# A change to a kernel

A Trainium2 kernel in raw Bass. Each change is traced through the code before it is run; then its result is given, and at the end why.

## The inputs

From the reference program:

~~~python
D_MODEL = 1024
BATCH = 1
SEQ = 128
DEPTH = 2
DEC_BATCH = 1
DEC_SEQ = 512
PAST_LEN = 256
GRID_W = 64
Q_BLOCK = 128
ROPE_THETA = 10000.0
EPS = 1e-6
N_MOD = 6
HEAD_DIM = 64
MIX_W = D_MODEL
MLA_HEADS = 6
MLA_NOPE = 32
MLA_ROPE = 32
MLA_V = 64
KV_RANK = 128
GQA_HEADS = 6
GQA_KV_HEADS = 2
GQA_GROUP = GQA_HEADS // GQA_KV_HEADS
DIFF_HEADS = 4
DIFF_QK = 32
DIFF_V = 64
MLA_W = MLA_HEADS * MLA_V
GQA_W = GQA_HEADS * HEAD_DIM
DIFF_W = DIFF_HEADS * DIFF_V
IN_SIZES = (MLA_HEADS * (MLA_NOPE + MLA_ROPE), KV_RANK, MLA_ROPE,
            GQA_HEADS * HEAD_DIM, GQA_KV_HEADS * HEAD_DIM, GQA_KV_HEADS * HEAD_DIM,
            DIFF_HEADS * 2 * DIFF_QK, DIFF_HEADS * 2 * DIFF_QK, DIFF_HEADS * DIFF_V)
IN_COLS = sum(IN_SIZES)
N_GROUPS = 4
EXPERTS_PER_GROUP = 4
N_EXPERTS = N_GROUPS * EXPERTS_PER_GROUP
TOP_K = 2
D_FF_EXPERT = 256
kernel_name = 'hybrid_diffusion_prefix_trunk_step'
~~~

The reference program's inputs, by name, type and shape:

~~~text
x_prompt: float32 [1, 128, 1024]
x_sample: float32 [1, 512, 1024]
c: float32 [1, 1024]
cache_mla_ckv: float32 [1, 2, 256, 128]
cache_mla_krope: float32 [1, 2, 256, 32]
cache_gqa_k: float32 [1, 2, 256, 2, 64]
cache_gqa_v: float32 [1, 2, 256, 2, 64]
cache_diff_k: float32 [1, 2, 256, 4, 2, 32]
cache_diff_v: float32 [1, 2, 256, 4, 64]
c_ctx: float32 [1024]
norm1_g: float32 [2, 1024]
norm2_g: float32 [2, 1024]
w_mod: float32 [2, 1024, 6144]
b_mod: float32 [2, 6144]
w_in: float32 [2, 1024, 1952]
mla_kv_norm_g: float32 [2, 128]
mla_w_uk: float32 [2, 128, 6, 32]
mla_w_uv: float32 [2, 128, 6, 64]
gqa_q_norm_g: float32 [2, 64]
gqa_k_norm_g: float32 [2, 64]
diff_lambda: float32 [2, 4, 32]
diff_norm_g: float32 [2, 64]
w_out: float32 [2, 1024, 1024]
moe_w_group: float32 [2, 1024, 4]
moe_b_group: float32 [2, 4]
moe_w_router: float32 [2, 1024, 16]
moe_b_router: float32 [2, 16]
moe_w_gate: float32 [2, 16, 1024, 256]
moe_w_up: float32 [2, 16, 1024, 256]
moe_w_down: float32 [2, 16, 256, 1024]
final_norm_g: float32 [1024]
~~~

## The kernel

This version passes the check below. Parts that the changes do not touch are left out, as marked.

~~~python
from contextlib import ExitStack, nullcontext
import numpy as np
import concourse.bass as bass
# ... lines 4 to 9 stand in the diff
P = 128
D = 1024
KC = D // P
DEPTH = 2
T_CTX, T_LAT, PAST = 128, 512, 256
NT = (T_CTX + T_LAT) // P
# ... lines 16 to 21 left out
NE, NGRP, EPG = 16, 4, 4
# ... lines 23 to 25 left out
N_ET = ((N_PAIR + NE * HALF) // HALF - 1 + 1) // 2
N_HALF = 2 * N_ET
# ... lines 28 to 34 left out
NU = 2 + NT
KCOL = [0, 128, 768, 256, 384, 512, 640]
SEEN = [0, 1, 3, 4, 5, 6]
KEYS = NU * P
# ... lines 39 to 55 left out
RING = 4
# ... lines 57 to 64 left out
LATE = (3, 2, 0, 1)
# ... lines 66 to 68 left out
def step_tables():
    at = [LATE[x % RING] for x in range(NE)] + [0]
# ... lines 71 to 97 left out
def trunk(nc, a, o):
    def scratch(name, shape, dt=F32):
        return nc.dram_tensor(name, shape, dt).ap()
    mod_rows = scratch("mod_rows", (DEPTH, 2, 6 * D))
    h_rows = scratch("h_rows", (NT * P, D))
    y_rows = scratch("y_rows", (N_SLOT, D))
    ctx = ExitStack()
    with ctx:
        def sb(name, cols, dt=F32):
            return ctx.enter_context(nc.sbuf_tensor(name, [P, cols], dt))
        def sem(name):
            return ctx.enter_context(nc.semaphore(name))
        x = sb("x", NT * D)
        hT_region = sb("hT_region", KC * NT * P)
        ring = sb("ring", RING * 4096)
        arena = sb("arena", 6 * KEYS + NU * 768 + NT * D)
        qT = sb("qT", 2 * D)
        work = sb("work", 3072)
        k_tok = sb("k_tok", 2 * 640)
# ... lines 117 to 123 stand in the diff
        kn_g = sb("kn_g", 64)
        df_col = sb("df_col", 1)
# ... lines 126 to 146 left out
        lt = sb("lt", NT * NT)
        rout_w = sb("rout_w", 2 * NT)
        tok_id = sb("tok_id", NT)
        lane = sb("lane", P)
        lane_w = sb("lane_w", 64)
        slots_i = sb("slots_i", 2 * NT, I32)
        idx = sb("idx", N_ET, I32)
        experts_i = sb("experts_i", EI_USED + 1, I32)
        ps = ctx.enter_context(nc.psum_tensor("ps", [P, 8, 512], F32))
        x_t = [x[:, t * D:(t + 1) * D] for t in range(NT)]
        hT = hT_region[:].rearrange("p (c n) -> p c n", c=KC)
        slot = [ring[:, s * 4096:(s + 1) * 4096] for s in range(RING)]
        kT = arena[:, 0:6 * KEYS].rearrange("p (j n) -> p j n", j=6)
        V0 = 6 * KEYS
        V = arena[:, V0:V0 + NU * 768].rearrange("p (u n) -> p u n", u=NU)
        Q0 = V0 + NU * 768
        q_tok = [arena[:, Q0 + t * D:Q0 + (t + 1) * D] for t in range(NT)]
        gate1c, gate1l = arena[:, 1024:2048], arena[:, 0:1024]
        b2b = arena[:, 2048:4096].rearrange("p (k n) -> p k n", k=2)
        gate2c = qT[:, 0:D]
        gain_f = arena[:, 0:1024]
        gain_b = q_tok[4]
        a2b = arena[:, Q0 + 2 * D:Q0 + 4 * D].rearrange("p (k n) -> p k n", k=2)
        DN0 = 4096
        y_out = [arena[:, 13312 + 1024 * s:13312 + 1024 * (s + 1)] for s in range(2)]
        hg = [hT_region[:, 1024 * s:1024 * (s + 1)] for s in range(2)]
        hgT = [hT_region[:, 2048 + 1024 * s:2048 + 1024 * (s + 1)].rearrange("p (c n) -> p c n", c=KC)
               for s in range(2)]
        y_in = [[v[:, 1024 * k:1024 * (k + 1)] for k in range(2)]
                for v in (hT_region[:, 0:2048], hT_region[:, 2048:4096], arena[:, V0 + 4 * 768:V0 + 4 * 768 + 2048],
                          arena[:, Q0 + D:Q0 + 3 * D], arena[:, Q0 + 3 * D:Q0 + 5 * D])]
        xn = [work[:, 1024 * s:1024 * (s + 1)] for s in range(2)]
        rope_c = work[:, 2048:2560]
        rope_s = work[:, 2560:3072]
        pr = [[ring[:, 3 * 4096 + 768 * (2 * s + k):3 * 4096 + 768 * (2 * s + k + 1)] for k in range(2)]
              for s in range(2)] + [[ring[:, 4 * 4096 - 1024:4 * 4096 - 256], q_tok[0][:, 0:768]]]
        prT = [work[:, 1536 * s:1536 * (s + 1)] for s in range(2)]
# ... lines 184 to 186 left out
        oT = hT
        h2T = work[:, 0:1024].rearrange("p (c n) -> p c n", c=KC)
        h2 = work[:, 1024:2048]
        xo_tmp = work[:, 2048:2432]
        logits = work[:, 2944:3044].rearrange("p (t n) -> p t n", t=NT)
        sig = [work[:, 256 * s:256 * (s + 1)] for s in range(2)]
        hid = [work[:, 512 + 256 * s:512 + 256 * (s + 1)] for s in range(2)]
        hidT = [work[:, 1024 + 256 * s:1024 + 256 * (s + 1)].rearrange("p (c n) -> p c n", c=2)
# ... lines 195 to 205 left out
        k64 = small[:, 140:150]
        iota_t = lane[:, 0:N_HALF]
        two = lane[:, 0:N_HALF:2]
        k_view = [k_tok[:, 640 * s:640 * (s + 1)] for s in range(2)]
        gate2l = modrow[:, 0:D]
        def mod_rows_of(j):
            if j < MOD_FIRST:
                r = 32 * (j // 2)
                return [modrow[r:r + 2, 512 * (j % 2) + 256 * h:512 * (j % 2) + 256 * (h + 1)] for h in range(2)]
            r, c = (64, 0)[j // 4 - 1], 256 * (j % 4)
# ... lines 216 to 222 left out
        def mod_cols(j):
            return slice(0, 128) if j < MOD_LAT else slice(384, 512)
# ... lines 225 to 248 left out
        s_yin = [sem(f"s_yin{t}") for t in range(NT)]
# ... lines 250 to 262 left out
        hT_evac = sem("hT_evac")
# ... lines 264 to 302 left out
        lg_ready = sem("lg_ready")
        r_sub = sem("r_sub")
# ... lines 305 to 310 stand in the diff
        idx_ready = sem("idx_ready")
        experts_ready = sem("experts_ready")
# ... lines 313 to 323 left out
        y1_ready = sem("y1_ready")
# ... lines 325 to 351 left out
        def y_copy_a(act, l, i):
            with if_used(act, i):
                act.wait_ge(dn_done[l], i + 1)
                y_buffer_free(act, l, i)
                act.activation(y_out[i % 2][:, 512:1024], ps[:, 6, :], ACT.Copy).then_inc(y_evac_a[l], 1)
# ... lines 357 to 372 left out
        def rt(n, base=work):
            v = base[:, RT[0]:RT[0] + n]
            RT[0] += n
            return v
        def v3(v, n):
            return v.rearrange("p (t n) -> p t n", n=n)
        def v4(v):
            return v.rearrange("p (t g e) -> p t g e", t=NT, g=NGRP)
        r_gm, r_gs, r_gex, r_gtop = rt(5), rt(20), rt(20), rt(5)
# ... lines 382 to 398 stand in the diff
                sp.dma_start(cond[:, k * KC:(k + 1) * KC], src.rearrange("(p c) -> p c", c=KC)).then_inc(s_cond, 16)
            def slot_free(g):
# ... lines 401 to 425 left out
            def down_of(l, e):
                if e >= RING:
                    sp.wait_ge(dn_done[l], steps_of(l, e - RING))
                at = DN0 + 2048 * LATE[e % RING]
# ... lines 430 to 433 left out
            for g, (kind, l, i, at) in enumerate(USES):
# ... lines 435 to 458 left out
                if kind == "in" and i < 2 and l >= 1:
                    sp.wait_ge(s_yin[i], l * 32)
                if USE_BEFORE[g] is not None:
                    slot_free(g)
                if kind == "out":
                    c0, c1 = WO_COLS[i]
                    wo, dst = a["w_out"][l], to[:, 0:KC * (c1 - c0)].rearrange("p (c n) -> p c n", c=KC)
                    for rows, p0, c_ in ((wo[0:384], 0, 0), (wo[384:576], 0, 3), (wo[576:768], 64, 3),
# ... lines 467 to 469 left out
                        sp.dma_start(dst[p0:p0 + np_, c_:c_ + nc_, :],
                                     rows.rearrange("(c p) n -> p c n", p=np_)[:, :, c0:c1]
                                     ).then_inc(w_landed[at], 16)
                    continue
                name, (c0, c1) = {"mod": ("w_mod", (i * 512, (i + 1) * 512)), "in": ("w_in", BLK[min(i, 3)])}[kind]
                sp.dma_start(to[:, 0:KC * (c1 - c0)].rearrange("p (c n) -> p c n", c=KC),
                             a[name][l].rearrange("(p c) n -> p c n", c=KC)[:, :, c0:c1]
                             ).then_inc(w_landed[at], 16)
        @block.gpsimd
        def _(pool):
            dma = pool.dma_start
# ... lines 481 to 486 stand in the diff
            pool.memset(inv9[:, 0:1], 1.0 / RANK)
            pool.memset(inv9[:, 1:9], 1.0 / 64)
# ... lines 489 to 492 left out
            pool.iota(tok_id[:], pattern=[[P, NT]], base=0, channel_multiplier=1,
                      allow_small_or_imprecise_dtypes=True)
            pool.iota(lane[:], pattern=[[1, P]], base=0, channel_multiplier=0,
# ... lines 496 to 500 left out
            pool.affine_select(out=tri[:], in_=tri[:], compare_op=ALU.is_gt, fill=0.0, base=0,
                               pattern=[[1, P]], channel_multiplier=-1)
            pool.affine_select(out=lt[:], in_=lt[:], compare_op=ALU.is_gt, fill=0.0, base=0,
# ... lines 504 to 575 left out
            for l in range(DEPTH):
# ... lines 577 to 584 left out
                if l == 0:
                    dma(y_rows[MIN_ET * P:, :].rearrange("(i p) n -> p i n", p=P),
                        x_t[0].unsqueeze(1).to_broadcast([P, N_ET - MIN_ET, D])).then_inc(s_fill, 16)
# ... lines 588 to 609 left out
                for t in range(NT - 1):
# ... lines 611 to 615 left out
                    if t == 3:
                        pool.wait_ge(qt_done, l * 2 * NT + 10)
                        dma(gain_b, row_b(a["norm2_g"][l], D)).then_inc(s_bcast, 16)
                pool.wait_ge(s_done, (l + 1) * NS)
                pool.wait_ge(s_ctxout, l * 96 + 96)
                dma(gate1c, row_b(mod_rows[l, 0, 2 * D:3 * D], D)).then_inc(s_gate1, 16)
                dma(gate1l, row_b(mod_rows[l, 1, 2 * D:3 * D], D)).then_inc(s_gate1, 16)
# ... lines 623 to 626 left out
                dma(gate2c, row_b(mod_rows[l, 0, 5 * D:6 * D], D)).then_inc(s_gate2, 16)
# ... lines 628 to 633 left out
                pool.wait_ge(idx_ready, l + 1)
# ... lines 635 to 642 left out
                for i in range(N_ET):
# ... lines 644 to 656 left out
                    if i == 1:
                        if l + 1 < DEPTH:
                            pool.wait_ge(modT_done, 2 * l + 4)
                        dma(gate2l, row_b(mod_rows[l, 1, 5 * D:6 * D], D)).then_inc(s_gate2, 16)
                        if l + 1 == DEPTH:
                            dma(gain_f, row_b(a["final_norm_g"], D)).then_inc(s_final, 16)
# ... lines 663 to 669 left out
                for t in range(NT):
                    for k in range(2):
# ... lines 672 to 674 left out
                        ).then_inc(s_yin[t], 16)
# ... lines 676 to 692 left out
        def _(act):
            act.wait_ge(s_cond, 32)
            act.activation(cond_e[:], cond[:], ACT.Exp, scale=-1.0).then_inc(c_e, 1)
# ... lines 696 to 702 left out
            def norm1_sums(l, t):
                if l >= 1:
                    act.wait_ge(x_ready, (l - 1) * NT + t + 1)
                elif t == 0:
                    act.wait_ge(s_x0, 16)
                else:
                    act.wait_ge(s_setup_dma, 16)
                if t >= 2:
                    act.wait_ge(hT_done, l * 2 * NT + 2 * (t - 1))
                act.activation(xn[t % 2], x_t[t], ACT.Square, scale=D ** -0.5,
                               accum_out=ss1[:, t:t + 1]).then_inc(ss1_ready, 1)
            def key_copies_a(l, u):
                act.wait_ge(k1_done, l * NU + u + 1)
                act.wait_ge(k2_done, l * NU + u + 1)
                act.activation(ckvT[:], ps[:, 4, 0:128], ACT.Copy)
                act.activation(kT[:, 3:6, KCOL[u]:KCOL[u] + P],
                               ps[:, 4, 128:512].rearrange("p (j n) -> p j n", j=3),
                               ACT.Copy).then_inc(kA_evac, 1)
            def key_copies_b(l, u):
                act.wait_ge(k2_done, l * NU + u + 2)
                act.activation(kT[:, 0:3, KCOL[u]:KCOL[u] + P],
                               ps[:, 5, 0:384].rearrange("p (j n) -> p j n", j=3), ACT.Copy)
                act.activation(V[:, u, 0:384], ps[:, 6, 0:384], ACT.Copy).then_inc(kB_evac, 1)
            norm1_sums(0, 0)
# ... lines 727 to 733 left out
            def final_sums(t):
                act.wait_ge(x_ready, (DEPTH - 1) * NT + t + 1)
                act.activation(work[:, 1024 * (t % 2):1024 * (t % 2 + 1)], x_t[t], ACT.Square, scale=D ** -0.5,
                               accum_out=ssf[:, t:t + 1]).then_inc(f_ss, 1)
                act.drain()
            for l in range(DEPTH):
                def hT_copy(t):
                    act.wait_ge(hT_done, l * 2 * NT + 2 * t + 2)
                    act.wait_ge(a1_ready, l + 1)
                    for q in range(4):
                        c = 4 + q
                        k = min(t, 1)
                        last = act.activation(hT[:, c, t * P:(t + 1) * P], ps[:, 7, q * P:(q + 1) * P],
                                              ACT.Identity, bias=mod_c[:, 0, k, c:c + 1],
                                              scale=mod_c[:, 1, k, c:c + 1])
                    last.then_inc(hT_evac, 1)
                def z_copies(t):
                    act.wait_ge(z_used_d, l * 4 * NT + 4 * t + 1)
                    act.activation(q_tok[t][:, 0:384].rearrange("p (h n) -> p h n", h=HM)[:, :, 0:32],
                                   ps[:, 0, 0:384].rearrange("p (h n) -> p h n", h=HM)[:, :, 0:32],
                                   ACT.Copy).then_inc(z_used_a, 1)
                    act.wait_ge(z_used_d, l * 4 * NT + 4 * t + 3)
                    act.activation(V[:, 2 + t, 384:512], ps[:, 2, 128:256], ACT.Copy).then_inc(z_used_a, 1)
                def z_copy_last(t):
                    act.wait_ge(z_used_d, l * 4 * NT + 4 * t + 4)
                    act.activation(V[:, 2 + t, 512:768], ps[:, 3, 256:512], ACT.Copy).then_inc(z_used_a, 1)
                hT_copy(0)
                if l == 0:
                    norm1_sums(0, 1)
                for t in range(NT):
                    if t >= 1:
                        key_copies_a(l, 1 + t)
                    if t + 2 < NT:
                        norm1_sums(l, t + 2)
# ... lines 768 to 777 left out
                def query_copy(t):
                    act.wait_ge(qt_done, l * 2 * NT + 2 * t + 2)
                    act.activation(qT[:, (t % 2) * D + 512:(t % 2) * D + 1024], ps[:, 5, :], ACT.Copy
# ... lines 781 to 789 left out
                def probsT(k, b):
# ... lines 791 to 796 left out
                    if t == 0:
                        act.activation(to.rearrange("p (a n) -> p a n", a=2)[:, :, 0:P],
                                       ps[:, 4, 0:2 * P].rearrange("p (a n) -> p a n", a=2),
                                       ACT.Copy).then_inc(pt_evac[0], 1)
                    else:
                        act.activation(to[:, 512 * b:512 * (b + 1)], ps[:, 4 + b, :], ACT.Copy).then_inc(pt_evac[b], 1)
                def out_copy(t, half):
                    act.wait_ge(pv_done, l * NUT + t * N_U + 4 * half + 4)
                    act.activation(oT[:, 4 * half:4 * half + 4, t * P:(t + 1) * P],
                                   ps[:, 7, :].rearrange("p (c n) -> p c n", c=4), ACT.Copy).then_inc(o_evac, 1)
# ... lines 807 to 833 left out
                def h2T_copy(t):
# ... lines 835 to 837 left out
                    act.activation(h2T[:, 4:8, :], ps[:, 7, :].rearrange("p (c n) -> p c n", c=4),
                                   ACT.Copy).then_inc(h2T_evac_a, 1)
# ... lines 840 to 849 left out
                def rows_in(i):
                    with if_used(act, i):
# ... lines 852 to 854 left out
                        act.activation(hgT[i % 2][:, 4:8, :], ps[:, 1, :].rearrange("p (c n) -> p c n", c=4),
                                       ACT.Copy).then_inc(gt_evac_a[l], 1)
                def gate_exp(i):
                    with if_used(act, i):
# ... lines 859 to 861 left out
                        act.activation(sig[i % 2], ps[:, 2 + i % 2, 0:FF], ACT.Exp, scale=-1.0
# ... lines 863 to 865 left out
                for i in range(N_ET + 1):
                    if i < N_ET:
                        gate_exp(i)
                    if i + 1 < N_ET:
                        rows_in(i + 1)
                    if i >= 1:
                        y_copy_a(act, l, i - 1)
                def scale_first(t):
                    act.wait_ge(s_yin[t], l * 32 + 32)
                    act.activation(y_in[t][0], y_in[t][0], ACT.Copy, scale=rout_w[:, t:t + 1]).then_inc(y1_ready, 1)
                if l + 1 < DEPTH:
                    for u in range(2):
                        key_copies_a(l + 1, u)
                        key_copies_b(l + 1, u)
                    scale_first(0)
                    scale_first(1)
                    norm1_sums(l + 1, 0)
                    scale_first(2)
                    norm1_sums(l + 1, 1)
                    for t in range(3, NT):
                        scale_first(t)
                else:
                    scale_first(0)
                    for t in range(NT):
                        if t + 1 < NT:
                            scale_first(t + 1)
                        final_sums(t)
        @block.vector
        def _(dve):
            tt, ts, stt, cp = dve.tensor_tensor, dve.tensor_scalar, dve.scalar_tensor_tensor, dve.tensor_copy
            red = dve.tensor_reduce
            dve.wait_ge(c_e, 1)
            ts(cond_e[:], cond_e[:], 1.0, None, ALU.add)
# ... lines 899 to 903 left out
            def final_scale(t):
                dve.wait_ge(s_final, 16)
                dve.wait_ge(f_rs, t + 1)
                stt(x_t[t], x_t[t], rsf[:, t:t + 1], gain_f, ALU.mult, ALU.mult).then_inc(f_out, 1)
            def add_experts(l, t):
                dve.wait_ge(s_yin[t], l * 32 + 32)
                dve.wait_ge(y1_ready, l * NT + t + 1)
                if t < 2:
                    dve.wait_ge(s_gate2, l * 32 + 32)
                y1, y2 = y_in[t]
                stt(y1, y2, rout_w[:, NT + t:NT + t + 1], y1, ALU.mult, ALU.add)
                dve.drain()
                tt(y1, y1, gate2l if t else gate2c, ALU.mult)
                dve.drain()
                tt(x_t[t], x_t[t], y1, ALU.add).then_inc(x_ready, 1)
                dve.drain()
            for l in range(DEPTH):
                def mod_columns():
                    dve.wait_ge(modT_done, 2 * l + 2)
                    dve.wait_ge(s_first, (l + 1) * (16 * N_SMALL_FIRST))
                    tt(mod_c, mod_colsT(l).rearrange("p (j c k) -> p j k c", j=2, k=2),
                       b1col[:].rearrange("p (j c) -> p j c", j=2).unsqueeze(2).to_broadcast([P, 2, 2, KC]), ALU.add)
                    dve.drain()
                    for k in range(2):
                        last = stt(mod_c[:, 1, k, :], mod_c[:, 1, k, :], 1.0, n1col[:], ALU.add, ALU.mult)
                    last.then_inc(a1_ready, 1)
                    dve.drain()
                def norm_x(t):
                    dve.wait_ge(rs1_ready, l * NT + t + 1)
                    ts(xn[t % 2], x_t[t], rs1[:, t:t + 1], None, ALU.mult).then_inc(xn_ready, 1)
                def hT_copy(t):
# ... lines 935 to 939 left out
                    last.then_inc(hT_evac, 1)
# ... lines 941 to 955 left out
                def z_block(t, b):
# ... lines 957 to 991 left out
                    elif b == 2:
# ... lines 993 to 995 left out
                        tt(kd_.rearrange("p (g n) -> p g n", g=GKV), kv.rearrange("p (g n) -> p g n", g=GKV),
                           kn_g[:].unsqueeze(1).to_broadcast([P, GKV, 64]), ALU.mult)
# ... lines 998 to 1000 left out
                        red(ss9[:, 7:9], junk[:, 0:128].rearrange("p (g n) -> p g n", g=GKV), AX.X, ALU.add)
# ... lines 1002 to 1007 left out
                    else:
# ... lines 1009 to 1011 left out
                        ts(kt[:, 0:128], kt[:, 0:128], rs9[:, 0:1], None, ALU.mult)
                        q3 = q_tok[t][:, 384:768].rearrange("p (h n) -> p h n", h=HG)
                        tt(q3, q3, rs9[:, 1:7].unsqueeze(2).to_broadcast([P, HG, 64]), ALU.mult)
                        k3 = kt[:, 256:384].rearrange("p (g n) -> p g n", g=GKV)
                        tt(k3, k3, rs9[:, 7:9].unsqueeze(2).to_broadcast([P, GKV, 64]),
                           ALU.mult)
                        dve.drain()
                        dve.sem_inc(k_ready, 1)
                norm_x(0)
                mod_columns()
                hT_copy(0)
                if l >= 1:
                    add_experts(l - 1, 2)
                else:
                    dve.wait_ge(s_rope, 16)
                for t in range(NT):
                    if t + 1 < NT:
                        norm_x(t + 1)
                    z_block(t, 0)
                    z_block(t, 1)
                    if l >= 1 and t < 2:
                        add_experts(l - 1, 3 + t)
# ... lines 1034 to 1042 left out
                red(lam4[:, 0:2], lw, AX.X, ALU.add).then_inc(lam_s, 1)
# ... lines 1044 to 1049 left out
                def query_copy(t):
                    dve.wait_ge(qt_done, l * 2 * NT + 2 * t + 1)
                    cp(qT[:, (t % 2) * D:(t % 2) * D + 512], ps[:, 4, :]).then_inc(qt_evac_d, 1)
                def row_max(k, m):
# ... lines 1054 to 1061 left out
                    ts(o_, i_, -pair_of(p)[4], None, ALU.mult, ALU.min, accum_out=col).then_inc(m_ready, 1)
# ... lines 1063 to 1067 left out
                def probsT(k):
# ... lines 1069 to 1072 left out
                    cp(prT[u % 2][:, 512:1024], ps[:, 5, :]).then_inc(pt_evac[1], 1)
                def difference(k):
# ... lines 1075 to 1093 left out
                    stt(to, p2, coef[:, 1:2], p1, ALU.mult, ALU.add).then_inc(d_ready, 1)
# ... lines 1095 to 1156 left out
                def h2T_copy(t):
# ... lines 1158 to 1160 left out
                    cp(h2T[:, 0:4, :], ps[:, 6, :].rearrange("p (c n) -> p c n", c=4)).then_inc(h2T_evac_d, 1)
# ... lines 1162 to 1193 left out
                red(r_gm, G, AX.X, ALU.max)
                dve.drain()
                tt(v3(r_gs, 4), G, bc(r_gm, 4), ALU.subtract).then_inc(r_sub, 1)
                first_of(G, r_gm, r_og)
                tt(v4(r_sel), E.rearrange("p t (g e) -> p t g e", g=NGRP),
                   v3(r_og, 4).unsqueeze(3).to_broadcast([P, NT, NGRP, EPG]), ALU.mult)
                dve.drain()
                red(v3(r_es, 4), r_sel.rearrange("p (t g e) -> p t e g", t=NT, g=NGRP), AX.X, ALU.add)
                dve.drain()
                red(r_m1, v3(r_es, 4), AX.X, ALU.max)
                dve.drain()
                first_of(v3(r_es, 4), r_m1, r_o1)
                stt(r_es2, r_o1, -3.0e38, r_es, ALU.mult, ALU.add)
                dve.drain()
                red(r_m2, v3(r_es2, 4), AX.X, ALU.max)
                dve.drain()
                tt(r_d, r_m2, r_m1, ALU.subtract).then_inc(r_sub, 1)
                first_of(v3(r_es2, 4), r_m2, r_o2)
                for O_, o_ in ((r_O1, r_o1), (r_O2, r_o2)):
# ... lines 1213 to 1233 stand in the diff
                dve.drain()
                red(r_nt, b3, AX.X, ALU.add)
                dve.drain()
                b5 = r_big[:, 0:NE * NE].rearrange("p (e s) -> p e s", e=NE)
                tt(b5, r_nt.unsqueeze(1).to_broadcast([P, NE, NE]),
                   r_le.rearrange("p (e s) -> p e s", e=NE), ALU.mult)
                dve.drain()
                red(r_incl, b5, AX.X, ALU.add)
                dve.drain()
                tt(r_excl, r_incl, r_nt, ALU.subtract)
                ts(r_par, r_incl[:, 0:NE:2], 0.5, None, ALU.mult)
                dve.drain()
                halves = lane[:, 0:N_ET + 1]
                b7 = r_big[:, 0:NE // 2 * (N_ET + 1)].rearrange("p (e s) -> p e s", s=N_ET + 1)
                tt(b7, r_par.unsqueeze(2).to_broadcast([P, NE // 2, N_ET + 1]),
                   halves.unsqueeze(1).to_broadcast([P, NE // 2, N_ET + 1]), ALU.is_equal)
                ts(r_lim[:, 0:NE:2], r_nt[:, 0:NE:2], float(HALF), -float(HALF), ALU.mult, ALU.add)
# ... lines 1251 to 1256 stand in the diff
                dve.drain()
                par2 = r_par.unsqueeze(1).unsqueeze(3).to_broadcast([P, NT, NE // 2, 2])
                a4 = r_add.rearrange("p (t e k) -> p t e k", t=NT, k=2)
                tt(a4, a4, par2, ALU.mult)
                ts(r_excl, r_excl, float(HALF), None, ALU.mult)
                dve.drain()
                tt(r_excl[:, 1:NE:2], r_excl[:, 1:NE:2], r_par, ALU.subtract)
                tt(r_rank, r_rank, r_add, ALU.add)
                dve.drain()
                tt(v3(r_rank, NE), v3(r_rank, NE), r_excl.unsqueeze(1).to_broadcast([P, NT, NE]), ALU.add)
                dve.drain()
                tt(r_O1, r_O1, r_rank, ALU.mult)
                tt(r_O2, r_O2, r_rank, ALU.mult)
                dve.drain()
                red(r_sl[:, 0:NT], v3(r_O1, NE), AX.X, ALU.add)
                red(r_sl[:, NT:2 * NT], v3(r_O2, NE), AX.X, ALU.add)
                dve.drain()
                def by_tile(v):
# ... lines 1275 to 1296 stand in the diff
                tt(b6, r_incl[row, :].unsqueeze(1).to_broadcast([1, N_HALF, NE]),
                   iota_t[row, :].unsqueeze(2).to_broadcast([1, N_HALF, NE]), ALU.is_le)
                b8 = r_wide[row, 0:NE * N_ET].rearrange("p (e i) -> p e i", e=NE)
                tt(b8, r_incl[row, :].unsqueeze(2).to_broadcast([1, NE, N_ET]),
                   two[row, :].unsqueeze(1).to_broadcast([1, NE, N_ET]), ALU.is_gt)
                dve.drain()
                red(r_ends[row, :], b8, AX.X, ALU.add)
                red(r_last[row, :], b6[:, 1:N_HALF:2, :], AX.X, ALU.add)
                dve.drain()
                cp(experts_i[row, EI_DONE:EI_DONE + NE], r_ends[row, :])
# ... lines 1307 to 1313 stand in the diff
                    tt(b9, b8, by_step[row, k, :].unsqueeze(1).to_broadcast([1, N_ET, 2 * NE]), ALU.mult)
                    dve.drain()
                    red(r_steps[row, k * N_ET:(k + 1) * N_ET], b9, AX.X, ALU.add)
                    dve.drain()
                a_ = r_steps[row, 0:N_ET]
                ts(experts_i[row, EI_RING:EI_RING + N_ET], a_, 4096.0, 4096.0 * LATE[0], ALU.mult, ALU.add)
                ts(experts_i[row, EI_ARENA:EI_ARENA + N_ET], a_, 2048.0, DN0 + 2048.0 * LATE[0], ALU.mult, ALU.add)
                ts(experts_i[row, EI_FORM:EI_FORM + N_ET], r_steps[row, N_ET:2 * N_ET], 2.0, None, ALU.add
                   ).then_inc(experts_ready, 1)
                dve.wait_ge(r_exp, 2 * l + 2)
                red(r_gtop, v3(r_gex, 4), AX.X, ALU.add)
                ts(r_den, r_ex2, 1.0, None, ALU.add)
# ... lines 1326 to 1328 left out
                dve.reciprocal(rout_w[:, 0:NT], r_den)
                dve.drain()
                tt(rout_w[:, NT:2 * NT], rout_w[:, 0:NT], r_ex2, ALU.mult)
                def rows_in(i):
                    with if_used(dve, i):
# ... lines 1334 to 1336 left out
                        cp(hgT[i % 2][:, 0:4, :], ps[:, 0, :].rearrange("p (c n) -> p c n", c=4)).then_inc(gt_evac_d[l], 1)
# ... lines 1338 to 1350 left out
                def hiddenT(i):
                    with if_used(dve, i):
# ... lines 1353 to 1355 left out
                        cp(hidT[i % 2], ps[:, 4, 0:FF].rearrange("p (c n) -> p c n", c=2)).then_inc(ht_evac[l], 1)
                def y_copy(i):
                    with if_used(dve, i):
                        dve.wait_ge(dn_done[l], i + 1)
                        y_buffer_free(dve, l, i)
                        cp(y_out[i % 2][:, 0:512], ps[:, 5, :]).then_inc(y_evac_d[l], 1)
# ... lines 1362 to 1364 left out
                for i in range(N_ET + 1):
# ... lines 1366 to 1368 left out
                        rows_in(i + 1)
                    if i < N_ET:
                        hidden(i)
                    if i >= 1:
                        y_copy(i - 1)
                for t in range(2 if l + 1 < DEPTH else NT):
                    add_experts(l, t)
                    if l == DEPTH - 1 and t >= 2:
                        final_scale(t - 2)
            for t in (NT - 2, NT - 1):
                final_scale(t)
        @block.tensor
        def _(pe):
            mm = pe.matmul
            def tr(out, in_):
                return pe.transpose(out, in_, ident[:])
            pe.sem_inc(k2_done, 1)
            pe.sem_inc(hT_evac, 1)
# ... lines 1387 to 1403 left out
            def mod_T(l):
# ... lines 1405 to 1407 left out
                for j in range(2):
                    if j == 1:
                        pe.wait_ge(modT_done, 2 * l + 1)
                    for c in range(KC):
                        at = 2 * (KC * j + c)
# ... lines 1413 to 1415 left out
            def keys1(l, u):
# ... lines 1417 to 1425 left out
                tr(ps[:, 4, 384:512], kt[:, 512:640]).then_inc(k1_done, 1)
            def keys2(l, u):
# ... lines 1428 to 1430 left out
                for j in range(3):
                    mm(ps[:, 5, j * P:(j + 1) * P], wuk[:, j * P:(j + 1) * P], ckvT[:], start=True, stop=False)
                    mm(ps[:, 5, j * P:(j + 1) * P], kt[:, 128:256], ident[:], start=False, stop=True)
                mm(ps[:, 6, 0:384], ckvT[:], wuv[:], start=True, stop=True).then_inc(k2_done, 1)
# ... lines 1435 to 1442 left out
            for l in range(DEPTH):
                w_slots = {}
                def landed(kind, i):
                    g = USE_AT[kind, l, i]
                    pe.wait_ge(w_landed[USES[g][3]], USE_CUM[g])
                    return slot[USES[g][3]]
                def hT_round(t, r):
                    pe.wait_ge(xn_ready, l * NT + t + 1)
                    pe.wait_ge(hT_evac, l * 2 * NT + 2 * t + r + 1)
                    if t == 0 and r == 0 and l >= 1:
                        pe.wait_ge(a1_ready, l + 1)
                    for q in range(4):
                        last = tr(ps[:, 7, q * P:(q + 1) * P], xn[t % 2][:, 4 * r + q:D:KC])
                    last.then_inc(hT_done, 1)
                def z_block(t, b):
                    if t == 0:
                        w_slots["in", b] = landed("in", b)
                        if b == 0:
                            pe.wait_ge(mod_evac, l * N_MOD + MOD_FIRST)
                        pe.wait_ge(hT_evac, l * 2 * NT + 3)
                    else:
# ... lines 1464 to 1466 left out
                        pe.wait_ge(hT_evac, l * 2 * NT + 2 * t + 3)
                    n = BLK[b][1] - BLK[b][0]
                    w = w_slots["in", b][:, 0:KC * n].rearrange("p (c n) -> p c n", c=KC)
                    for c in range(KC):
                        last = mm(ps[:, b, 0:n], hT[:, c, t * P:(t + 1) * P], w[:, c, :],
# ... lines 1472 to 1598 left out
                pe.wait_ge(hT_evac, (l + 1) * (2 * NT) + 1)
# ... lines 1600 to 1649 left out
                def router(t):
# ... lines 1651 to 1653 left out
                    for c in range(KC):
                        last = mm(ps[:, 6, 0:20], h2T[:, c, :], w[:, c, :], start=(c == 0), stop=(c == KC - 1))
# ... lines 1656 to 1671 left out
                if l + 1 < DEPTH:
                    mod_chunk(l + 1, 0)
# ... lines 1674 to 1689 stand in the diff
                        pe.wait_ge(s_hg[l][i % 2], 16 * (i // 2 + 1))
                        if i >= 1:
# ... lines 1692 to 1695 left out
                        for c in range(KC):
                            last = tr(ps[:, c // 4, (c % 4) * P:(c % 4 + 1) * P], hg[i % 2][:, c:D:KC])
# ... lines 1698 to 1831 left out
~~~

## The check

Each version is built for the chip and then run in the instruction-level simulator with its race detector on. The run must end, and the outputs must be finite and agree with the reference within bounds. A version can fail by a data race, a semaphore race, a deadlock, NaN or inf, wrong values, a read of memory that it has not written, or a refusal by the build. The simulator fills memory that was never written with NaN and refuses most reads of bytes that still belong to an earlier tile.

## Change 1, to the kernel above

~~~diff
--- before.py
+++ after.py
@@ -4,6 +4,7 @@
 from concourse import mybir
 F32 = mybir.dt.float32
 I32 = mybir.dt.int32
+BF16 = mybir.dt.bfloat16
 ALU = mybir.AluOpType
 ACT = mybir.ActivationFunctionType
 AX = mybir.AxisListType
@@ -117,7 +118,8 @@
         ckvT = sb("ckvT", P)
         ident = sb("ident", P)
         ones = sb("ones", P)
-        tri = sb("tri", P)
+        tri = sb("tri", P, BF16)
+        ones_b = sb("ones_b", P, BF16)
         rope = sb("rope", NT * 96)
         kv_g = sb("kv_g", RANK)
         qn_g = sb("qn_g", 64)
@@ -305,6 +307,7 @@
         r_exp = sem("r_exp")
         r_mask = sem("r_mask")
         r_count = sem("r_count")
+        r_ranked = sem("r_ranked")
         slots_ready = sem("slots_ready")
         r_hot = sem("r_hot")
         r_rows = sem("r_rows")
@@ -382,17 +385,19 @@
         r_t1, r_t2, r_t3, r_og = rt(20), rt(20), rt(5), rt(20)
         r_sel, r_es, r_m1, r_m2, r_o1, r_o2 = rt(80), rt(20), rt(5), rt(5), rt(20), rt(20)
         r_es2, r_d, r_ex2, r_den = rt(20), rt(5), rt(5), rt(5)
-        r_O1, r_O2, r_M = rt(80), rt(80), rt(80)
-        r_cn, r_rank, r_big, r_add = rt(80), rt(80), rt(N_HALF * NE), rt(80)
+        r_O1, r_O2 = rt(80), rt(80)
+        r_rank, r_big, r_add = rt(80), rt(N_HALF * NE), rt(80)
         r_c, r_nt, r_incl, r_excl = rt(16), rt(16), rt(16), rt(16)
-        r_sl, r_tl, r_ex = rt(2 * NT), rt(2 * NT), rt(1)
+        r_Mb = rt(40).bitcast(BF16)
+        r_lane, r_tile = rt(2 * NT).bitcast(I32), rt(2 * NT).bitcast(I32)
+        r_sl, r_row, r_ex = rt(2 * NT), rt(N_ET), rt(1)
         r_ends, r_last = rt(NE), rt(N_ET)
         r_par, r_lim, r_steps, r_le = rt(NE // 2), rt(NE), rt(2 * N_ET), rt(NE * NE)
         assert RT[0] <= 2048
         r_wide = hT_region[:, 4352:4352 + N_HALF * NE]
         tile_hot = hT_region[:, 2048:2048 + 2 * NT * N_ET].rearrange("p (k i) -> p k i", i=N_ET)
-        pair_tok = hT_region[:, 2560:2560 + 2 * NT * N_ET].rearrange("p (k i) -> p k i", i=N_ET)
-        place_hot = hT_region[:, 3072:3072 + 2 * NT * P].rearrange("p (k n) -> p k n", n=P)
+        pair_ids = hT_region[:, 2560:2560 + 2 * NT * N_ET].bitcast(BF16).rearrange("p (k j i) -> p k j i", j=2, i=N_ET)
+        place_hot = hT_region[:, 3072:3072 + NT * P].bitcast(BF16).rearrange("p (k n) -> p k n", n=P)
         @block.sync
         def _(sp):
             for k, src in enumerate((a["c_ctx"], a["c"][0])):
@@ -481,6 +486,7 @@
             for v in (ident[:], wuk[:], sel64[:], k_tok[:]):
                 pool.memset(v, 0.0)
             pool.memset(tri[:], 1.0)
+            pool.memset(ones_b[:], 1.0)
             pool.memset(ones[:], 1.0)
             pool.memset(lt[:], 1.0)
             pool.memset(negh, -0.5)
@@ -1213,21 +1219,12 @@
                     tt(O_.rearrange("p (t e g) -> p t g e", t=NT, e=EPG), v3(r_og, 4).unsqueeze(3).to_broadcast([P, NT, NGRP, EPG]),
                        v3(o_, 4).unsqueeze(2).to_broadcast([P, NT, NGRP, EPG]), ALU.mult)
                 dve.drain()
-                tt(r_M, r_O1, r_O2, ALU.add).then_inc(r_mask, 1)
+                tt(r_Mb, r_O1, r_O2, ALU.add).then_inc(r_mask, 1)
                 tt(r_le.rearrange("p (e s) -> p e s", e=NE), lane[:, 0:NE].unsqueeze(2).to_broadcast([P, NE, NE]),
                    lane[:, 0:NE].unsqueeze(1).to_broadcast([P, NE, NE]), ALU.is_ge)
                 dve.wait_ge(r_count, l + 1)
-                cp(r_cn, ps[:, 6, 128:208])
-                cp(r_rank, ps[:, 6, 256:336])
-                dve.drain()
-                big4 = r_big[:, 0:NT * NE * NT].rearrange("p (t e s) -> p t e s", t=NT, e=NE)
-                tt(big4, r_cn.rearrange("p (s e) -> p e s", e=NE).unsqueeze(1).to_broadcast([P, NT, NE, NT]),
-                   v3(lt[:], NT).unsqueeze(2).to_broadcast([P, NT, NE, NT]), ALU.mult)
-                red(r_c, r_cn.rearrange("p (s e) -> p e s", e=NE), AX.X, ALU.add)
-                dve.drain()
-                red(v3(r_add, NE), big4, AX.X, ALU.add)
-                dve.drain()
-                tt(r_rank, r_rank, r_add, ALU.add)
+                red(r_c, ps[:, 6, 128:208].rearrange("p (s e) -> p e s", e=NE), AX.X, ALU.add)
+                dve.drain()
                 b3 = r_big[:, 0:NE * C_MAX].rearrange("p (e s) -> p e s", e=NE)
                 tt(b3, r_c.unsqueeze(2).to_broadcast([P, NE, C_MAX]),
                    k64.unsqueeze(1).to_broadcast([P, NE, C_MAX]), ALU.is_gt)
@@ -1251,6 +1248,9 @@
                 ts(r_lim[:, 1:NE:2], r_nt[:, 1:NE:2], 0.0, float(HALF), ALU.mult, ALU.add)
                 dve.drain()
                 red(r_par, b7, AX.X, ALU.add)
+                dve.wait_ge(r_ranked, l + 1)
+                cp(r_rank, ps[:, 5, 0:NT * NE])
+                dve.drain()
                 tt(v3(r_add, NE), v3(r_rank, NE), r_lim.unsqueeze(1).to_broadcast([P, NT, NE]), ALU.is_ge)
                 dve.drain()
                 ts(r_par, r_par, -float(HALF), float(HALF), ALU.mult, ALU.add)
@@ -1275,22 +1275,18 @@
                     return v.unsqueeze(2).to_broadcast([P, 2 * NT, N_ET])
                 tiles = iota_t[:, 0:N_ET].unsqueeze(1).to_broadcast([P, 2 * NT, N_ET])
                 cp(slots_i[:], r_sl).then_inc(slots_ready, 1)
-                ts(r_tl, r_sl, 1.0 / P, None, ALU.mult)
-                dve.drain()
-                tt(tile_hot, by_tile(r_tl), tiles, ALU.is_ge)
-                dve.drain()
-                red(r_tl, tile_hot, AX.X, ALU.add)
-                dve.drain()
-                ts(r_tl, r_tl, -1.0, None, ALU.add)
-                dve.drain()
-                stt(r_sl, r_tl, -float(P), r_sl, ALU.mult, ALU.add)
-                tt(tile_hot, by_tile(r_tl), tiles, ALU.is_equal)
-                dve.drain()
-                tt(place_hot, r_sl.unsqueeze(2).to_broadcast([P, 2 * NT, P]),
+                dve.drain()
+                ts(r_lane, slots_i[:], P - 1, None, ALU.bitwise_and)
+                ts(r_tile, slots_i[:], P.bit_length() - 1, None, ALU.arith_shift_right)
+                dve.drain()
+                tt(tile_hot, by_tile(r_tile), tiles, ALU.is_equal)
+                tt(place_hot, r_lane.unsqueeze(2).to_broadcast([P, 2 * NT, P]),
                    lane[:].unsqueeze(1).to_broadcast([P, 2 * NT, P]), ALU.is_equal)
-                tok = tok_id[:].unsqueeze(2).to_broadcast([P, NT, N_ET])
+                ts(pair_ids[:, :, 0, :], tile_hot, tok_id[:, 0:1], None, ALU.mult)
                 for k in range(2):
-                    last = tt(pair_tok[:, k * NT:(k + 1) * NT, :], tile_hot[:, k * NT:(k + 1) * NT, :], tok, ALU.mult)
+                    one = slice(k * NT, (k + 1) * NT)
+                    last = tt(pair_ids[:, one, 1, :], tile_hot[:, one, :],
+                              lane[:, 0:NT].unsqueeze(2).to_broadcast([P, NT, N_ET]), ALU.mult)
                 last.then_inc(r_hot, 1)
                 b6 = r_big[0:1, :].rearrange("p (i e) -> p i e", e=NE)
                 row = slice(0, 1)
@@ -1307,7 +1303,9 @@
                 cp(experts_i[row, EI_USED:EI_USED + 1], r_ends[row, NE - 1:NE])
                 ts(experts_i[row, EI_LAST:EI_LAST + N_ET], r_last[row, :], 1.0, float(NE), ALU.add, ALU.min)
                 dve.wait_ge(r_rows, l + 1)
-                cp(idx[:], ps[:, 6, 352:352 + N_ET]).then_inc(idx_ready, 1)
+                cp(r_row, ps[:, 6, 352 + N_ET:352 + 2 * N_ET])
+                dve.drain()
+                stt(idx[:], r_row, float(P), ps[:, 6, 352:352 + N_ET], ALU.mult, ALU.add).then_inc(idx_ready, 1)
                 b8 = r_big[row, :].rearrange("p (i n) -> p i n", n=2 * NE)
                 b9 = r_wide[row, :].rearrange("p (i n) -> p i n", n=2 * NE)
                 for k in range(2):
@@ -1674,16 +1672,21 @@
                     mod_chunk(l + 1, 1)
                 pe.wait_ge(r_mask, l + 1)
                 pe.wait_ge(lg_ready, l * NT + NT)
-                mm(ps[:, 6, 128:208], ones[:], r_M, start=True, stop=True)
-                mm(ps[:, 6, 256:336], tri[:], r_M, start=True, stop=True).then_inc(r_count, 1)
+                mm(ps[:, 6, 128:208], ones_b[:], r_Mb, start=True, stop=True).then_inc(r_count, 1)
+                for t in range(NT):
+                    at, one = ps[:, 5, NE * t:NE * (t + 1)], r_Mb[:, NE * t:NE * (t + 1)]
+                    last = mm(at, tri[:], one, start=True, stop=(t == 0))
+                    for k in range(t):
+                        last = mm(at, ones_b[:], r_Mb[:, NE * k:NE * (k + 1)], start=False, stop=(k == t - 1))
+                last.then_inc(r_ranked, 1)
                 if l + 1 < DEPTH:
                     mod_chunk(l + 1, 2)
                     mod_chunk(l + 1, 3)
                     mod_T(l + 1)
                 pe.wait_ge(r_hot, l + 1)
                 for k in range(2 * NT):
-                    last = mm(ps[:, 6, 352:352 + N_ET], place_hot[:, k, :], pair_tok[:, k, :],
-                              start=(k == 0), stop=(k == 2 * NT - 1))
+                    last = mm(ps[:, 6, 352:352 + 2 * N_ET], place_hot[:, k, :],
+                              pair_ids[:, k, :, :].rearrange("p j i -> p (j i)"), start=(k == 0), stop=(k == 2 * NT - 1))
                 last.then_inc(r_rows, 1)
                 def rows_T(i):
                     with if_used(pe, i):
~~~

### Trace

1. The diff, in order.
   - It adds a `BF16` alias. `tri` becomes BF16, and `ones_b` (BF16, 128 columns) is new.
   - It adds semaphore `r_ranked`.
   - Scratch in `work`: `r_M`, `r_cn` and `r_tl` go. `r_Mb` (BF16 view), `r_lane` and `r_tile` (I32 views) and `r_row` come.
   - `hT_region`: `pair_tok` becomes `pair_ids` (BF16, with an extra axis j), and `place_hot` becomes BF16.
   - Pool: a memset of `ones_b`.
   - DVE: the mask goes to `r_Mb`, `r_c` is reduced straight from bank 6, and ranks are copied from bank 5 after `r_ranked`.
   - DVE: lane and tile come from integer operations on `slots_i`, the one-hots are rebuilt, and `idx` combines two column blocks.
   - PE: one count matmul into bank 6, 15 rank matmuls into bank 5, and row matmuls of width `2 * N_ET`.

2. Sizes. With 1280 pairs and `HALF` 64, `N_ET` = (1280 + 1024)/64 - 1 + 1 = 36, halved to 18. The numbers 1280 and 64 are inferred, since those constants are left out; the shapes below hold for any `N_ET`. `r_Mb` is 40 words, so 80 BF16 = NT*NE. `pair_ids` is 10*N_ET words, so 20*N_ET BF16 = 10 x 2 x N_ET. `place_hot` is 640 words, so 1280 BF16 = 10 x 128. With 18, `tile_hot` is 2048..2228, `pair_ids` 2560..2740 and `place_hot` 3072..3712, all disjoint. SBUF grows by no word: `tri` loses 256 bytes and `ones_b` adds 256. Scratch removes 170 words plus nothing else of note and adds 60 + `N_ET`, so the `assert` holds. The shapes agree.

3. Are the new constants written before PE reads them? `pool.memset(ones_b[:], 1.0)` stands beside the `tri` and `ones` memsets, in the same setup stream. The setup signal is in left-out lines, but it stands after the `affine_select` of `tri`, which PE already needed. The Trainium skill says program order does not order the Q7 cores with each other, but `ones_b` is not re-read on Pool. Closed as far as printed.

4. Rank matmuls. For t=0: `tri` with start and stop. For t=1: `tri` with start, then `ones_b` on k=0 with stop. For t=4: `tri`, then k=0..3, with stop at k=3. Does a later start destroy an earlier group? The skill's PSUM page says `first_mm` clears bits over the bank and leaves data; each group ends before the next starts, and columns 16t..16t+15 are disjoint. `tri` keeps m - p > 0, so output m counts p < m, and `ones_b` adds earlier tiles. This equals the old `lt` sum. Values up to 1280 accumulate in fp32. Closed.

5. Bank order. `red(r_c, ps[:, 6, ...])` follows `dve.wait_ge(r_count, l + 1)`, and PE's next writes go to bank 5. `cp(r_rank, ps[:, 5, 0:NT * NE])` follows `dve.wait_ge(r_ranked, l + 1)`, raised by the last of the in-order matmuls (1 for l=0, 2 for l=1). The next printed bank 5 use is the expert result; it depends on gathers that wait on `idx_ready`, which DVE raises after that copy. Whether `mod_chunk` or an unseen reader uses bank 5 stands in left-out lines and is not guessed at.

6. Integer part. `cp(slots_i[:], r_sl)` is followed by a drain, then `bitwise_and` with 127 and `arith_shift_right` by 7, I32 in and out. A slot of 300 gives lane 44 and tile 2. Pool only reads `slots_i` after `slots_ready`. A drain follows before `r_lane` and `r_tile` are read. Comparing I32 with fp32 goes through fp32 and is exact at this size. Closed.

7. The one-hots. After that drain the DVE stream runs:
   `tt(tile_hot, by_tile(r_tile), tiles, ALU.is_equal)`
   `tt(place_hot, r_lane..., lane..., ALU.is_equal)`
   `ts(pair_ids[:, :, 0, :], tile_hot, tok_id[:, 0:1], None, ALU.mult)`
   then, for k = 0 and 1, `tt(pair_ids[:, one, 1, :], tile_hot[:, one, :], ...)`.
   Does anything order the write of `tile_hot` with its reads? The removed block had `tt(tile_hot, ..., is_equal)`, `dve.drain()`, `tt(place_hot...)`, and only then the reads of `tile_hot`. That drain has gone, and the new one stands before the write. No semaphore wait stands between either.

8. Could queue order suffice? The skill's VectorE page says the automatic pipeline flush does not make a same-engine read-after-write safe and that the compiler treats one as needing a semaphore. It also reports that one intervening DVE operation removed the staleness on silicon, and `place_hot` (1280 elements) is such an operation. So values would probably be right. That is a measurement of timing, however, not an order. The printed kernel puts a drain at each dependence of this kind, for example between `tt(b7...)`, `ts(r_lim...)` and `red(r_par, b7...)`, where an operation also intervenes. A race detector that looks for an ordering finds none for `tile_hot`. The pair is left unordered on each schedule and in both layers.

9. The remaining places. PE's read of `pair_ids` and `place_hot` follows `r_hot`, attached to the last `tt`; `place_hot` and the j=0 half precede it on the in-order engine. BF16 holds p up to 127 and tiles 0..4 exactly. The row matmul fills columns 352..387 of bank 6, inside 512. `cp(r_row...)`, a drain, then `stt(idx[:], r_row, 128, ps...)` takes one PSUM input, giving 128*tile + p. `r_Mb` is read by PE after `r_mask`. These close.

10. Weighing. Shapes, arithmetic and semaphore counts agree, and no wrong value is expected. The one fault met is the missing drain between the write of `tile_hot` and the `ts` that reads it, unordered in each run. The forecast is that the race detector reports it in the first layer's routing. The doubt left is whether the detector accepts the intervening operation.

Verdict before the run: it fails with a data race (chance of passing: 10 in 100).

### Result

The version failed with a data race.

~~~text
RaceCondition: Single-core race (core 0)
READ(hT_region) without proper synchronization with prior op WRITE(hT_region) which is DVE instruction #592, but this READ is only synchronized with DVE instructions through #591.
Prior Instruction I-4920 : DVE TensorTensor out=[dt.float32@hT_region_set+2048:[[5120, 128], [1, 180]]] in=[dt.int32@work_set+1310:[[3072, 128], [1, 10], [0, 18]], dt.float32@lane_set:[[128, 128], [0, 10], [1, 18]]] op=AluOpType.is_equal 
Current Instruction I-4922 : DVE TensorScalarPtr out=[dt.bfloat16@hT_region_set+5120:[[10240, 128], [36, 10], [1, 18]]] in=[dt.float32@hT_region_set+2048:[[5120, 128], [1, 180]], dt.float32@tok_id_set:[[5, 128], [1, 1]]] op0=AluOpType.mult reverse0=False op1=AluOpType.bypass reverse1=False apply_transpose=False is_tensor_scalar_addr=False is_scalar_tensor_tensor=False is_tensor_tensor_scan=False negate_second_output=False 
~~~

## Trying a fix

Step 7 found this fault. DVE instruction #592 (I-4920) is the `is_equal` write of `tile_hot` at `hT_region` 2048, 180 elements; I-4922, synchronised only through #591, is the `ts` into `pair_ids[:, :, 0, :]`. A drain just before that `ts` also covers both later `tt` reads of `tile_hot`.

~~~diff
--- before.py
+++ after.py
@@ -1283,4 +1283,5 @@
                 tt(place_hot, r_lane.unsqueeze(2).to_broadcast([P, 2 * NT, P]),
                    lane[:].unsqueeze(1).to_broadcast([P, 2 * NT, P]), ALU.is_equal)
+                dve.drain()
                 ts(pair_ids[:, :, 0, :], tile_hot, tok_id[:, 0:1], None, ALU.mult)
                 for k in range(2):
~~~

The drain completes the writes of `tile_hot` and `place_hot` before the three instructions that read `tile_hot`, in both layers. It changes no count, no space and no value. The other new dependences on DVE already have a drain or a wait. The remaining risk is a fault hidden so far: a use of bank 5 in left-out lines such as `mod_chunk`, or a check of the row matmul and `idx`. That risk looks moderate to small. Chance of passing: 84 in 100.

The patched version passed the check.

The run confirms that the drain orders the reads of `tile_hot`, and no second fault showed; the patched version was not run on a chip. The patch cures the fault. A drain directly after the `tile_hot` write would order that read too. The forecast's risk over bank 5 in `mod_chunk` rested on left-out lines; the check reported nothing there.

## Why change 1 failed

By the Trainium skill's VectorE page, program order on one engine does not make a read after a write safe. The run shows that the race detector does not count an intervening operation as order either. Before the change, a `dve.drain()` stood between the final write of `tile_hot` and `tt(place_hot, ...)`, ahead of every reader.

On the chip, the page reports one intervening DVE operation removing the staleness. By that measurement the 1280-element `place_hot` would probably protect the read; this kernel was not run on a chip.

The trace in hindsight. Step 7 decided it, naming the write and its first reader; step 8 rightly foresaw that the intervening operation would not count as an order. The message also settles the inferred `N_ET`: its pattern `[0, 18]` gives 18.

Step 4 is false in "Values up to 1280": `r_es2` masks the first choice, so a token counts at most once per expert, and a rank over 640 tokens is at most 639. The finding is untouched.

Steps 3 and 5 rested in part on left-out lines. So did step 8's "a drain at each dependence of this kind", since the body of `first_of` is not printed. The patched version passed with those lines as they stand.

To carry over. When a rewritten chain of VectorE operations drops drains, check for every buffer that a drain, or a wait on a semaphore that covers the write, stands between its last write and its first read; here an unrelated operation in between did not satisfy the race detector, though the skill page found one enough in the cases it measured on silicon.
